# A change to a kernel

A Trainium2 kernel in Tile. Each change is traced through the code before it is run; then its result is given, and at the end why.

## The inputs

From the reference program:

~~~python
D_MODEL = 2048
BATCH = 1
SEQ = 256
DEPTH = 1
MEM_LEN = 256
CHUNK = 64
RET_HEADS = 4
RET_DK = 256
RET_DV = 256
GLA_HEADS = 4
GLA_DK = 128
GLA_DV = 256
GLA_LOWRANK = 16
GLA_TAU = 16.0
MIX_WIDTH = RET_HEADS * RET_DV + GLA_HEADS * GLA_DV
ROPE_BASE = 10000.0
MEM_HEADS = 4
MEM_HEAD_DIM = D_MODEL // MEM_HEADS
N_GROUPS = 4
EXPERTS_PER_GROUP = 8
N_EXPERTS = N_GROUPS * EXPERTS_PER_GROUP
EXPERT_FF = 512
FINE_TOP_K = 2
MOE_BLOCK = 128
LN_EPS = 1e-5
DEEPNORM_ALPHA = (2 * DEPTH) ** 0.25
DEEPNORM_BETA = (8 * DEPTH) ** -0.25
IN_SIZES = (RET_HEADS * RET_DK, RET_HEADS * RET_DK, RET_HEADS * RET_DV, RET_HEADS * RET_DV,
            GLA_HEADS * GLA_DK, GLA_HEADS * GLA_DK, GLA_HEADS * GLA_DV, GLA_HEADS * GLA_DV,
            GLA_LOWRANK)
IN_WIDTH = sum(IN_SIZES)
kernel_name = "hymba_retnet_gla_hmoe_deepnorm"
_drawn_inputs = setup_inputs
def setup_inputs(seed: int = 0) -> dict:
    key = jax.random.key(seed)
    ks = jax.random.split(key, 26)
    nrm = jax.random.normal
    L, D = DEPTH, D_MODEL
    offset = jax.random.randint(ks[2], (BATCH, 1), 0, 1024, dtype=jnp.int32)
    positions = offset + jnp.arange(SEQ, dtype=jnp.int32)[None, :]
    return {
        "x": nrm(ks[0], (BATCH, SEQ, D), jnp.float32),
        "mem": nrm(ks[1], (BATCH, MEM_LEN, D), jnp.float32),
        "positions": positions,
        "w_in": nrm(ks[3], (L, D, IN_WIDTH)) * D ** -0.5,
        "w_gla_a2": nrm(ks[4], (L, GLA_LOWRANK, GLA_HEADS * GLA_DK)) * GLA_LOWRANK ** -0.5,
        "b_gla_a": 0.1 * nrm(ks[5], (L, GLA_HEADS * GLA_DK)),
        "g_gla_norm": 1.0 + 0.02 * nrm(ks[6], (L, GLA_DV)),
        "w_mix_out": nrm(ks[7], (L, MIX_WIDTH, D)) * MIX_WIDTH ** -0.5 * DEEPNORM_BETA,
        "ln1_g": 1.0 + 0.02 * nrm(ks[8], (L, D)),
        "ln1_b": 0.02 * nrm(ks[9], (L, D)),
        "w_mq": nrm(ks[10], (L, D, D)) * D ** -0.5,
        "w_mk": nrm(ks[11], (L, D, D)) * D ** -0.5,
        "w_mv": nrm(ks[12], (L, D, D)) * D ** -0.5,
        "w_mo": nrm(ks[13], (L, D, D)) * D ** -0.5 * DEEPNORM_BETA,
        "ln2_g": 1.0 + 0.02 * nrm(ks[14], (L, D)),
        "ln2_b": 0.02 * nrm(ks[15], (L, D)),
        "w_route_group": nrm(ks[16], (L, D, N_GROUPS)) * D ** -0.5,
        "b_route_group": 0.01 * nrm(ks[17], (L, N_GROUPS)),
        "w_route_expert": nrm(ks[18], (L, D, N_EXPERTS)) * D ** -0.5,
        "b_route_expert": 0.01 * nrm(ks[19], (L, N_GROUPS, EXPERTS_PER_GROUP)),
        "w_exp_gate": nrm(ks[20], (L, N_EXPERTS, D, EXPERT_FF)) * D ** -0.5,
        "w_exp_up": nrm(ks[21], (L, N_EXPERTS, D, EXPERT_FF)) * D ** -0.5,
        "w_exp_down": nrm(ks[22], (L, N_EXPERTS, EXPERT_FF, D)) * EXPERT_FF ** -0.5 * DEEPNORM_BETA,
        "ln3_g": 1.0 + 0.02 * nrm(ks[23], (L, D)),
        "ln3_b": 0.02 * nrm(ks[24], (L, D)),
    }
def setup_inputs(seed=0):
    import zlib
    import numpy as np
    out = dict(_drawn_inputs(seed))
    spreads = {}
    factors = {'b_gla_a': 4.42,
     'g_gla_norm': 8.0,
     'b_route_group': 26.7,
     'b_route_expert': 13.577,
     'ln3_g': 8.314,
     'ln3_b': 8.186}
    for name, (base, spread) in spreads.items():
        noise = np.random.default_rng([zlib.crc32(name.encode()), seed]).standard_normal(out[name].shape)
        drawn = base * np.exp(spread * noise) if base else spread * noise
        out[name] = __import__('jax').numpy.asarray(drawn.astype(out[name].dtype))
    for name, factor in factors.items():
        out[name] = (out[name] * factor).astype(out[name].dtype)
    return out
~~~

## The kernel

This version passes the check below. Parts that the changes do not touch are left out, as marked.

~~~python
import math
from contextlib import ExitStack
import numpy as np
import concourse.bass as bass
import concourse.tile as tile
from concourse import mybir
from concourse.bass import ds
from concourse._compat import with_exitstack
F32 = mybir.dt.float32
F32R = mybir.dt.float32r
BF16 = mybir.dt.bfloat16
I32 = mybir.dt.int32
AF = mybir.ActivationFunctionType
OP = mybir.AluOpType
AX = mybir.AxisListType
PSUM = bass.MemoryType.PSUM
D = 2048
T = 256
EPS = 1e-5
ALPHA = 2.0 ** 0.25
NE = 32
# ... lines 22 to 37 stand in the diff
    return bass.AP(tensor=ap1d.tensor, offset=ap1d.offset + off, ap=[[0, parts], [1, n]])
@with_exitstack
def layer(ctx: ExitStack, tc: tile.TileContext, a, out):
# ... lines 41 to 53 stand in the diff
        return sm.tile(list(shape), dt, name=name, tag="s1", bufs=6)
    def s2(name, shape=(128, 2, T), dt=F32):
        return sm.tile(list(shape), dt, name=name, tag="s2", bufs=9)
    def acc_ps(shape=(128, 512)):
        return ps.tile(list(shape), F32, name="acc", tag="acc")
    def aux_ps(shape):
        return ps.tile(list(shape), F32, name="aux", tag="aux")
    mm = pe.matmul
    x2 = a["x"][0]
# ... lines 63 to 66 left out
    def dense_piece(w, c0, nk, ncol, k0):
        ap = a["w_dense"][len(pieces)].rearrange("p (k f) -> p k f", k=nk)
        specs.append((w, c0, nk, ncol, k0))
        def load():
            t = half([128, nk, ncol], name="wr")
            sp.dma_start(out=t, in_=ap)
            return t
        pieces.append((load, nk, ncol))
        return len(pieces) - 1
    def load_one():
        raws[st_["loaded"]] = pieces[st_["loaded"]][0]()
        st_["loaded"] += 1
    def pump():
# ... lines 80 to 87 stand in the diff
        xraws[i] = load()
        xs[kind] += n
        xs["loaded"] += 1
    def xpump(n=1000):
        while n and xs["loaded"] < len(xpieces):
            _, kind, c = xpieces[xs["loaded"]]
            if xs[kind] + c > lim[kind]:
# ... lines 95 to 97 left out
    def xtake(i):
        while xs["loaded"] <= i:
            xload_one()
        _, kind, n = xpieces[i]
        xs[kind] -= n
        t = xraws.pop(i)
        xpump()
        return t
    def ensure_split(n):
        while st_["split"] < min(n, len(pieces)):
            i = st_["split"]
            _, nk, ncol = pieces[i]
            while st_["loaded"] <= i:
                load_one()
            raw = raws.pop(i)
            hi = half([128, nk, ncol], F32R, name="wh")
            lo = half([128, nk, ncol], F32R, name="wl")
# ... lines 115 to 124 left out
    flags = set()
    def need(f):
        while f not in flags:
            yield False
    bgq2 = []
# ... lines 130 to 149 left out
    def l1_block(ids, xT, evac, nbg=1):
        accs = [acc_ps() for _ in range(2)]
        for q, i in enumerate(ids):
            hi, lo = get_split(i)
            for kc in range(2):
                K = 2 * q + kc
                xt = xT[K // 4][:, K % 4]
                for t in range(2):
                    xh, xl = xt[:, 0, t * 128:(t + 1) * 128], xt[:, 1, t * 128:(t + 1) * 128]
                    mm(accs[t], xh, hi[:, kc], start=(K == 0), stop=False)
                    mm(accs[t], xh, lo[:, kc], start=False, stop=False)
                    mm(accs[t], xl, hi[:, kc], start=False, stop=(K == 15))
            for _ in range(nbg):
                step()
        evac(accs)
    def l2_block(ids, xT, evac, nbg=1, pre=None):
        accs = [acc_ps() for _ in range(2)]
        for q, i in enumerate(ids):
            if pre is not None:
                pre(q)
            hi, lo = get_split(i)
# ... lines 171 to 185 left out
    def l2_sum(dst, acc, scale=None):
        t = s1("l2t")
        if scale is None:
            act.activation(t, acc[:, T:], AF.Copy)
            dve.tensor_tensor(dst, acc[:, :T], t, op=OP.add)
        else:
            act.activation(t, acc[:, T:], AF.Copy, scale=scale)
            dve.scalar_tensor_tensor(dst, acc[:, :T], scale, t, op0=OP.mult, op1=OP.add)
    def l1_ids(w, c0):
        return [dense_piece(w, c0, 2, 512, 2 * q) for q in range(8)]
# ... lines 196 to 202 stand in the diff
    causal = cB[:, 1792:2048]
    ustr = cp.tile([128, 128], BF16, name="ustr")
    pool.iota(ij, pattern=[[1, T]], base=0, channel_multiplier=-1, allow_small_or_imprecise_dtypes=True)
# ... lines 206 to 212 stand in the diff
    ones = cp.tile([128, 128], F32, name="ones")
    pool.memset(ones, 1.0)
# ... lines 215 to 218 left out
    ids = {}
# ... lines 220 to 251 left out
    def make_T(src, dst, affine=None):
        for q in range(8):
            p = aux_ps([128, 2, T])
            for k in range(2):
                kc = 2 * q + k
# ... lines 257 to 262 left out
            else:
                g, b = affine
                f = s2("fT")
                for k in range(2):
                    kc = 2 * q + k
                    act.activation(f[:, k], p[:, k], AF.Identity, scale=g[:, kc:kc + 1], bias=b[:, kc:kc + 1])
                act.activation(d[:, :, 0], f, AF.Copy)
# ... lines 270 to 276 stand in the diff
        dve.tensor_tensor(dst[:, :, 1], src, dst[:, :, 0].bitcast(F32), op=OP.subtract)
    xraw = []
    def load_x(q):
        t = half([128, 4, T], name="xr4")
        sp.dma_start(out=t, in_=a["x_T"][:, 4 * q:4 * q + 4])
        xraw.append(t)
    def first(q):
# ... lines 284 to 290 left out
                    split_x(xT[k][:, c:c + 2], xraw[k][:, c:c + 2])
                ensure_split(k + 1)
# ... lines 293 to 299 stand in the diff
    wa2 = cA[:, 1024:1536]
    bga = cA[:, 1536:2048]
    pool.memset(cA[:, 512:1536], 0.0)
# ... lines 303 to 311 left out
        sp.dma_start(out=wgl[:, :, :16], in_=a["w_gl"])
# ... lines 313 to 315 left out
        sp.dma_start(out=bga, in_=bcast_rows(a["b_gla_a"][0], 512))
        yield True
        sp.dma_start(out=pos_i, in_=bcast_rows(a["positions"][0], T))
        sp.dma_start(out=invf, in_=a["inv_freq"])
        sp.dma_start(out=gnb, in_=bcast_rows(a["g_gla_norm"][0], 256))
        flags.add("small")
        yield True
        sp.dma_start(out=ln2g, in_=a["ln2_g"].rearrange("l (p k) -> (l p) k", k=16))
        sp.dma_start(out=ln2b, in_=a["ln2_b"].rearrange("l (p k) -> (l p) k", k=16))
        yield True
        sp.dma_start(out=wr[:, :, 32:36], in_=a["w_route_group"][0].rearrange("(k p) f -> p k f", p=128))
        sp.dma_start(out=wr[:, :, 0:32], in_=a["w_route_expert"][0].rearrange("(k p) f -> p k f", p=128))
        yield True
        sp.dma_start(out=br[:, 32:36], in_=bcast_rows(a["b_route_group"][0], 4))
        sp.dma_start(out=br[:, 0:32], in_=bcast_rows(a["b_route_expert"][0].rearrange("g e -> (g e)"), 32))
# ... lines 331 to 333 left out
    def bg_consts():
# ... lines 335 to 374 left out
        for h in range(4):
            lg = float(np.log1p(-np.exp2(np.float32(-5.0 - h))).astype(np.float32))
            e = s1("dexp")
            act.activation(e, rel, AF.Exp, scale=lg)
            dve.scalar_tensor_tensor(Dm[:, h], e, 0.0625, causal, op0=OP.mult, op1=OP.mult)
# ... lines 380 to 386 stand in the diff
    rrs = cp.tile([128, 2, 8], F32, name="rrs")
    def bg_gla():
        yield from need("consts")
        pg = aux_ps([128, 512])
        for k in range(4):
            for j in range(4):
                K = 4 * j + k
                mm(pg[32 * j:32 * j + 32].rearrange("p (a b) -> p a b", a=2), wgl[:, K],
                   xT[K // 4][:, K % 4].bitcast(F32), start=(k == 0), stop=(k == 3))
        glr = s1("glr")
# ... lines 397 to 403 stand in the diff
            mm(pz, glr[:, t * 128:(t + 1) * 128], wa2, start=True, stop=True)
            dve.tensor_tensor(ex[:, t], pz, bga, op=OP.add)
# ... lines 406 to 409 left out
        act.activation(ex, ex, AF.Ln, bias=1.0)
        dve.tensor_tensor(la, la, ex, op=OP.subtract)
# ... lines 412 to 418 stand in the diff
            for k in range(2):
                h = 2 * hp + k
                mm(pb[:, k], la[:, 0, h * 128:(h + 1) * 128], causal, start=True, stop=False)
                mm(pb[:, k, 128:], la[:, 1, h * 128:(h + 1) * 128], causal[:, :128], start=False, stop=True)
            act.activation(gb[:, 2 * hp:2 * hp + 2], pb, AF.Copy)
# ... lines 424 to 432 stand in the diff
        Sc = s1("Sc", (128, 2, 4, 32))
        def scores(qs, ks, mi):
# ... lines 435 to 498 left out
        act.activation(S[2], p, AF.Copy)
# ... lines 500 to 506 stand in the diff
                for k in range(2):
                    h = 2 * hp + k
                    vs = slice(1024 + h * 256, 1024 + (h + 1) * 256)
                    if t == 0:
                        mm(po[:, k], S[0][:, h], vt[0][:, vs], start=True, stop=True)
                    else:
                        mm(po[:, k], S[2][:, h], vt[0][:, vs], start=True, stop=False)
# ... lines 514 to 605 left out
    bgq2.append(bg_small())
    bgq.append(bg_consts())
    bgq.append(bg_gla())
    for h in range(4):
        bgq.append(bg_ret(h))
    for h in range(2):
# ... lines 612 to 618 stand in the diff
    for b in range(2):
        l1_block(ids["rv", b], xT, ev_v(512 * b))
    for h in range(4):
        l2_block(ids["rk", h], xT, rotary(h, "k"))
        l2_block(ids["rq", h], xT, rotary(h, "q"))
# ... lines 624 to 630 stand in the diff
    def bg_memT():
        yield True
        yield True
        for q in range(8):
            split_x(memT[q // 2][:, 2 * (q % 2):2 * (q % 2) + 2], mtok[q // 4][:, 2 * (q % 4):2 * (q % 4) + 2])
            yield True
    bgq.append(bg_memT())
# ... lines 638 to 644 stand in the diff
        for i, n in enumerate(("ln1_g", "ln1_b", "ln2_g", "ln2_b")):
            sp.dma_start(out=lnr[16 * i:16 * i + 16], in_=a[n].rearrange("l (k p) -> (l k) p", p=128))
        yield True
        yield from make_T(rows(mixed), mT)
        pl = aux_ps([128, 64])
        pe.transpose(pl, lnr, ident[:64, :64])
        act.activation(lnT, pl, AF.Copy)
        yield True
    bgq.append(bg_mT())
    def ev_k(b):
# ... lines 655 to 666 stand in the diff
                act.activation(vm[t][:, 512 * b:512 * b + 512], accs[t], AF.Copy)
# ... lines 668 to 686 stand in the diff
    def ln_rstd(n=4):
# ... lines 688 to 692 left out
    def normalize(h):
        dve.scalar_tensor_tensor(nb1, lnmv[:, :, 0], -1.0, lnrs[:, :, 1], op0=OP.mult, op1=OP.mult)
# ... lines 695 to 703 stand in the diff
    def bg_h1T():
        yield True
        yield True
        yield from make_T(rows(h1), h1T, affine=(lnT[:, 0:16], lnT[:, 16:32]))
        flags.add("h1T")
# ... lines 709 to 721 left out
        for _ in range(5):
# ... lines 723 to 748 left out
    oT = {}
    ISC = 512.0 ** -0.5
    qTs = {}
    def ev_q(b):
        h, hf = divmod(b, 2)
        def evac(accs):
            if hf == 0:
                qTs[h] = [half([128, 4, T], F32R, name="qT") for _ in range(2)]
            for f in range(2):
                t = s1("qs")
                l2_sum(t, accs[f])
                hi, lo = (x[:, 2 * hf + f] for x in qTs[h])
                act.activation(hi, t, AF.Copy)
                dve.tensor_tensor(lo, t, hi.bitcast(F32), op=OP.subtract)
# ... lines 763 to 769 stand in the diff
            for f in range(4):
                i = 4 * h + f
                qh, ql = (x[:, f, t * 128:(t + 1) * 128] for x in q)
                kh, kl = (x[i // 8][:, i % 8] for x in (kH, kL))
# ... lines 774 to 788 left out
        pp = aux_ps([128, 2, T])
        for m in range(2):
            for t in range(2):
                pe.transpose(pp[:, m, t * 128:(t + 1) * 128], pr[:, t, m * 128:(m + 1) * 128], ident)
        pH, pL = s2("pH", dt=F32R), s2("pL", dt=F32R)
        act.activation(pH, pp, AF.Copy)
        dve.tensor_tensor(pL, pp, pH.bitcast(F32), op=OP.subtract)
# ... lines 796 to 802 stand in the diff
                i = 4 * h + 2 * fp + k
                for m in range(2):
                    vh, vl = (x[m][:, i * 128:(i + 1) * 128] for x in (vH, vL))
# ... lines 806 to 808 left out
            d = oT[h][:, 2 * fp:2 * fp + 2]
# ... lines 810 to 838 stand in the diff
        l2_block(ids["mq", b], h1T, ev_q(b))
        if b % 2:
            bgq.append(bg_att(b // 2))
    att = list(bgq)
    rt = ctx.enter_context(tc.tile_pool(name="rt", bufs=1))
    def r(shape, name):
        return rt.tile([128] + shape, F32, name=name)
# ... lines 846 to 854 left out
        sp.dma_start(out=lnrow[16 * i:16 * i + 16], in_=a[n].rearrange("l (k p) -> (l k) p", p=128))
# ... lines 856 to 884 left out
        dve.scalar_tensor_tensor(d, d, ALPHA, acc, op0=OP.mult, op1=OP.add)
    def mo_stats(t, c0, n):
        for c in range(c0, c0 + n, 256):
            dve.bn_stats(lnst[:, t, c // 256], h1[t][:, c:c + 256])
    par = []
    def bg_mo(c0, n, accs):
        for t in range(2):
            mo_evac(t, c0, n, accs[t])
            mo_stats(t, c0, n)
        yield True
# ... lines 895 to 915 stand in the diff
        def load():
            src = dn_rows(e)[:, k, c0:c0 + n]
            if kind == "s":
                ts = [s2("dn", (128, 512)) for _ in range(n // 512)]
# ... lines 920 to 960 stand in the diff
        step()
        for g in list(par):
            if next(g, None) is None:
# ... lines 964 to 970 stand in the diff
    def mo_piece(i, b, h, kp):
        hi, lo = get_split(i)
        for kc in range(2):
            xt = oT[h][:, 2 * kp + kc]
            K = 4 * h + 2 * kp + kc
            for t in range(2):
                xh, xl = xt[:, 0, t * 128:(t + 1) * 128], xt[:, 1, t * 128:(t + 1) * 128]
                mm(accs[b][t], xh, hi[:, kc], start=(K == 0), stop=False)
                mm(accs[b][t], xh, lo[:, kc], start=False, stop=False)
                mm(accs[b][t], xl, hi[:, kc], start=False, stop=(K == 15))
    for h in range(3):
        for kp in range(2):
            for b in range(3):
                mo_piece(ids["mo", h, b, kp], b, h, kp)
# ... lines 985 to 991 stand in the diff
            mo_piece(ids["mo", 3, b, kp], b, 3, kp)
            mo_step()
        par.append(bg_mo(512 * b, 512, accs[b]))
    pa = {b: [(aux_ps if b == 6 else acc_ps)([128, 256]) for _ in range(2)] for b in (6, 7)}
    for n, (b, q) in enumerate(MOQ):
        hi, lo = get_split(ids["mo", b][q])
        for kc in range(4):
            K = 4 * q + kc
            xt = oT[q][:, kc]
            for t in range(2):
                xh, xl = xt[:, 0, t * 128:(t + 1) * 128], xt[:, 1, t * 128:(t + 1) * 128]
# ... lines 1003 to 1011 stand in the diff
        if (b, q) == (6, 3):
            par.append(bg_mo(1536, 256, pa[6]))
# ... lines 1014 to 1020 stand in the diff
    h2 = h1
# ... lines 1022 to 1038 left out
    for _ in range(20):
# ... lines 1040 to 1063 left out
        dve.tensor_reduce(m, src, axis=AX.X, op=OP.max)
        dve.tensor_tensor(oh, src, bc(m[:, :, :, None], R5), op=OP.is_equal)
        dve.tensor_tensor(oh, oh, bc(desc[:, None, None, :], R5), op=OP.mult)
        dve.tensor_reduce(k, oh, axis=AX.X, op=OP.max)
# ... lines 1068 to 1082 left out
    for _ in range(4):
        mm(warm[:, :128], ident, ident, start=True, stop=True)
    rk1 = r([2, NE], "rk1")
    dve.scalar_tensor_tensor(rk1, prk, 1.0, A, op0=OP.add, op1=OP.mult)
    def onehot(dst, e0, n):
        dve.tensor_tensor(dst, bc(io1[:, None, None, :], [2, n, CAP]),
# ... lines 1089 to 1100 stand in the diff
        m = 4 if e0 else 2
        for q in range(16 // m):
            p = aux_ps([128, m, n * CAP])
# ... lines 1104 to 1106 left out
            for k in range(m):
                kc = m * q + k
# ... lines 1109 to 1115 left out
    for _ in range(3):
# ... lines 1117 to 1148 left out
        dve.tensor_reduce(cmx, pct, axis=AX.X, op=OP.max)
        dve.tensor_scalar(thr, thr, cmx, None, op0=OP.is_lt)
        dve.tensor_reduce(nov, thr, axis=AX.X, op=OP.add)
        dve.tensor_scalar(nit, nov, float(NE), None, op0=OP.mult)
        yield True
    def overflow():
        n = nc.values_load(nit[0:1, 0:1], min_val=0, max_val=8 * NE,
                           skip_runtime_bounds_check_because="a sum of eight comparisons times NE")
        with tc.If(n > 0):
            with tc.For_i(0, n, 1) as i:
# ... lines 1159 to 1180 left out
                for kc in range(16):
                    dve.tensor_scalar(ox[:, kc], px[:, kc], ln2g[:, kc:kc + 1], ln2b[:, kc:kc + 1],
                                      op0=OP.mult, op1=OP.add)
                pt = aux_ps([CAP, T])
                for t in range(2):
                    pe.transpose(pt[:, t * 128:(t + 1) * 128], oG[:, t], ident)
                oGT = s1("oGT", (CAP, T))
# ... lines 1188 to 1196 stand in the diff
                hh = sm.tile([128, 128], F32, name="ehh", tag="e", bufs=1)
                act.activation(hh, pgu[0], AF.Silu)
                dve.tensor_tensor(hh, pgu[1], hh, op=OP.mult)
                ph = aux_ps([128, 128])
                pe.transpose(ph, hh, ident)
                hht = sm.tile([128, 128], F32, name="eht", tag="et", bufs=1)
                act.activation(hht, ph, AF.Copy)
# ... lines 1204 to 1218 left out
    ov1 = r([CAP], "ov1")
    pool.iota(ov1, pattern=[[1, CAP]], base=1, channel_multiplier=0, allow_small_or_imprecise_dtypes=True)
    fo = []
    def row_bcast(i, c):
        p = aux_ps([128, 512])
        for k in range(4):
            r0 = 16 * i + 4 * c + k
# ... lines 1226 to 1232 stand in the diff
            for t in range(2):
                dve.scalar_tensor_tensor(fo[t][:, sl], h2[t][:, sl], ALPHA, g, op0=OP.mult, op1=OP.mult)
                dve.scalar_tensor_tensor(fo[t][:, sl], b, ALPHA, fo[t][:, sl], op0=OP.mult, op1=OP.add)
# ... lines 1236 to 1243 stand in the diff
        yield True
        odd = s1("odd", (6, 4))
        oi = odd[:, 0:1].bitcast(I32)
# ... lines 1247 to 1253 stand in the diff
        yield True
        for c in range(4):
            for i in range(2):
                act.activation(gb3[i][:, c * 512:c * 512 + 512], row_bcast(2 + i, c), AF.Copy)
            yield True
    ys, GT = {}, {}
# ... lines 1260 to 1287 left out
    LAST = NE - 1
    for e in range(NE):
        for x in batches[1:]:
            if x[0] == e + 2:
                bgq.append(gather(*x))
        while e not in xe:
# ... lines 1294 to 1303 stand in the diff
            overflow()
        if e == LAST - 2:
            bgq.append(bg_gb3())
        gu_ids, dn_ids = eids[e]
        pg = acc_ps([128, 256])
        if e == 1:
            bgq.append(bg_gates())
        for q in range(8):
# ... lines 1312 to 1322 stand in the diff
            if e or q > 3:
# ... lines 1324 to 1335 stand in the diff
        dve.tensor_tensor(hh, pg[:64], hh, op=OP.mult)
        step()
# ... lines 1338 to 1340 left out
        hht = sm.tile([128, 4, 32], F32, name="eht", tag="et", bufs=1)
        act.activation(hht.rearrange("p (a b) t -> p b a t", a=2), pt.rearrange("p b (a t) -> p b a t", a=2), AF.Copy)
# ... lines 1343 to 1345 left out
        py = acc_ps()
        n = 0
        for i in dn_ids:
            for w in xtake(i):
                k, j = divmod(n, 4)
# ... lines 1351 to 1357 stand in the diff
        if e % GB == GB - 1:
            bgq.append(combine(tuple(range(e - GB + 1, e + 1))))
        if e == LAST - 1:
            bgq.append(combine(tuple(range(LAST - LAST % GB, LAST))))
    drain()
    g3, b3, row3 = gb3
# ... lines 1364 to 1366 left out
    def down(i):
        c0, n = LASTC[i]
        py = acc_ps([128, n])
# ... lines 1370 to 1375 left out
    def finish(i):
        c0, n = LASTC[i]
# ... lines 1378 to 1407 left out
        sp.dma_start(out=out[0, t * 128:(t + 1) * 128, sl], in_=fo[t][:, sl])
# ... lines 1409 to 1417 left out
    for i, (t, c) in enumerate((t, c) for t in range(2) for c in range(3)):
        sl = slice(c * 512, (c + 1) * 512)
        p = acc_ps()
        mm(p, nbT[:, t * 128:(t + 1) * 128], row3[:, sl], start=True, stop=True)
        dve.scalar_tensor_tensor(fo[t][:, sl], fo[t][:, sl], lnrs[:, t, 1:2], p, op0=OP.mult, op1=OP.add)
        store(t, sl)
        if i == 1:
# ... lines 1425 to 1431 stand in the diff
    f = np.float32(10000.0) ** (-np.arange(half, dtype=np.float32) / np.float32(half))
    return {"inv_freq": f.astype(np.float32).reshape(128, 1)}
# ... lines 1434 to 1445 stand in the diff
    import concourse.bacc as bacc
    from concourse.bass_utils import run_bass_kernel_spmd
    nc = bacc.Bacc("TRN2", target_bir_lowering=False, num_devices=1, dynamic_dma_scratch_size=2048)
    arrays, aps = {}, {}
    inputs = {n: np.asarray(v) for n, v in inputs.items()}
    feed = {n: np.ascontiguousarray(inputs[n]) for n in _INS}
    feed.update(_consts())
# ... lines 1453 to 1460 left out
    for i, (w, c0, nk, n, k0) in enumerate(specs):
# ... lines 1462 to 1464 left out
~~~

## The check

Each version is built for the chip and then run in the instruction-level simulator with its race detector on. The run must end, and the outputs must be finite and agree with the reference within bounds. A version can fail by a data race, a semaphore race, a deadlock, NaN or inf, wrong values, a read of memory that it has not written, or a refusal by the build. The simulator fills memory that was never written with NaN and refuses most reads of bytes that still belong to an earlier tile. Tile gives a tile its slot at its first write; tiles of one tag take their slots in the order in which the code first writes them, while other ready work may be reordered; a deadlock over slots is found when the kernel is built. The race detector takes semaphore waits and drains, with what follows from them, as order. Queue order serves between TensorE's matmuls and transposes, except in the row-tile case below; on another engine it does not order a compute instruction's write after an earlier compute instruction's read, whatever the distance. It also counts as data races, when nothing orders them, two engines on one PSUM bank and 32-partition quadrant, reads included; two matmuls from different row tiles of one tiling mode into one bank and quadrant; and two Pool instructions in which different Q7 cores both read or both write the same 16 partitions, the cores being counted from each operand's start partition. A wait on an engine's compute instruction covers its earlier compute instructions. Most reads of SBUF or PSUM bytes last written under another tensor's name are refused, padding included.

## Change 1, to the kernel above

~~~diff
--- before.py
+++ after.py
@@ -22,16 +22,14 @@
 FF = 512
 CAP = 32
 FIRST = 32
-NU = 17
+NP = 8
+NQ = 3
 NH = 12
-NP = 3
-U1 = 9
-U2 = 7
-NSPLIT = 4
 ND = 272
 OVERFLOW = True
 MOQ = [(6, 0), (6, 1), (7, 0), (6, 2), (6, 3), (7, 1), (7, 2), (7, 3)]
 MOH = [4, 4, 4, 4, 5, 8, 10, 12]
+MOP = [5, 5, 5, 5, 5, 6, 6, 7]
 MOX = [0, 0, 1, 0, 0, 1, 9, 9]
 LASTC = [(0, 512), (512, 512), (1024, 512), (1536, 256), (1792, 256)]
 def bcast_rows(ap1d, n, off=0, parts=128):
@@ -41,13 +39,15 @@
     nc = tc.nc
     pe, act, dve, pool, sp = nc.tensor, nc.scalar, nc.vector, nc.gpsimd, nc.sync
     cp = ctx.enter_context(tc.tile_pool(name="cp", bufs=1))
-    up = ctx.enter_context(tc.tile_pool(name="up", bufs=NU))
+    pp = ctx.enter_context(tc.tile_pool(name="pp", bufs=NP))
     hp_ = tc.alloc_tile_pool(name="hp", bufs=NH, side="right")
     sm = ctx.enter_context(tc.tile_pool(name="sm", bufs=2))
     ps = ctx.enter_context(tc.tile_pool(name="ps", bufs=4, space=PSUM))
     ctx.enter_context(tc.manual_schedule())
-    def unit(shape, dt=F32, name="u"):
-        return up.tile(shape, dt, name=name, tag="u")
+    def pair(shape, dt=F32, name="p"):
+        return pp.tile(shape, dt, name=name, tag="p")
+    def single(shape, dt=F32, name="s8"):
+        return sm.tile(shape, dt, name=name, tag="s8", bufs=1)
     def half(shape, dt=F32, name="h"):
         return hp_.tile(shape, dt, name=name, tag="h")
     def s1(name, shape=(128, T), dt=F32):
@@ -80,8 +80,8 @@
         while st_["loaded"] < len(pieces) and st_["loaded"] - st_["split"] < st_["raw"]:
             load_one()
     xpieces, xraws = [], {}
-    xs = dict(loaded=0, u=0, h=0, s=0, p=0)
-    lim = dict(u=0, h=0, s=0, p=0)
+    xs = dict(loaded=0, h=0, s=0, p=0, q=0)
+    lim = dict(h=0, s=0, p=0, q=0)
     def xload_one():
         i = xs["loaded"]
         load, kind, n = xpieces[i]
@@ -196,7 +196,8 @@
     def l2_ids(w, c0):
         return [dense_piece(w, c0, 4, 256, 4 * q) for q in range(4)]
     ident = cp.tile([128, 128], F32, name="ident")
-    cB = unit([128, D], name="cB")
+    cBA = pair([128, 2, D], name="cBA")
+    cB, cA = cBA[:, 0], cBA[:, 1]
     sincos = cB[:, 0:512].rearrange("p (a b) -> p a b", a=2)
     Dm = cB[:, 512:1536].rearrange("p (h n) -> p h n", h=4)
     ij = cB[:, 1536:1792]
@@ -206,7 +207,7 @@
     dve.tensor_scalar(ident, ij[:, :128], 0.0, None, op0=OP.is_equal)
     dve.tensor_scalar(ustr, ij[:, :128], 0.0, None, op0=OP.is_gt)
     warm = aux_ps([128, 128])
-    for _ in range(6):
+    for _ in range(12):
         mm(warm, ident, ident, start=True, stop=True)
     eps_t = cp.tile([128, 1], F32, name="eps_t")
     pool.memset(eps_t, EPS)
@@ -270,7 +271,8 @@
                 dve.tensor_tensor(d[:, :, 1], f, d[:, :, 0].bitcast(F32), op=OP.subtract)
             yield True
     def split_T(name):
-        return [unit([128, 4, 2, T], F32R, name=f"{name}{i}") for i in range(4)]
+        ts = [pair([128, 2, 4, 2, T], F32R, name=f"{name}{i}") for i in range(2)]
+        return [t[:, i] for t in ts for i in range(2)]
     xT = split_T("xT")
     def split_x(dst, src):
         act.activation(dst[:, :, 0], src, AF.Copy)
@@ -293,7 +295,6 @@
         if q == 2:
             st_["raw"], st_["ahead"] = 2, 3
             pump()
-    cA = unit([128, D], name="cA")
     pos_i = cA[:, 0:T].bitcast(I32)
     gnb = cA[:, T:2 * T]
     wgl = cA[:, 512:1024].rearrange("p (k f) -> p k f", k=16)
@@ -380,7 +381,8 @@
             yield True
         flags.add("consts")
         yield True
-    gqk = unit([128, 2, 4, T], name="gqk")
+    gl0 = pair([128, 2, D], name="gqk")
+    gqk = gl0[:, 0].rearrange("p (a h t) -> p a h t", a=2, h=4)
     vt, mixed = [], []
     rstat = cp.tile([128, 2, 4, 2], F32, name="rstat")
     gss = cp.tile([128, 2, 4], F32, name="gss")
@@ -397,7 +399,7 @@
         l2_sum(glr, pg)
         yield True
         yield True
-        lx = unit([128, 2, 2, 512], name="lx")
+        lx = gl0[:, 1].rearrange("p (a t f) -> p a t f", a=2, t=2)
         la, ex = lx[:, 0], lx[:, 1]
         for t in range(2):
             pz = aux_ps([128, 512])
@@ -412,7 +414,8 @@
         yield True
         yield True
         yield True
-        gbE = unit([128, 2, 4, T], name="gbE")
+        gl1 = pair([128, 2, D], name="gbE")
+        gbE = gl1[:, 0].rearrange("p (a h t) -> p a h t", a=2, h=4)
         gb, E = gbE[:, 0], gbE[:, 1]
         for hp in range(2):
             pb = aux_ps([128, 2, T])
@@ -424,9 +427,10 @@
         yield True
         yield from need("gqk")
         gq, gk = gqk[:, 0], gqk[:, 1]
-        Sa = unit([128, 3, 4, 128], name="Sa")
+        Sa = gl1[:, 1, :1536].rearrange("p (c h n) -> p c h n", c=3, h=4)
         S = [Sa[:, c] for c in range(3)]
-        QK = [unit([128, 2, 4, T], name=f"QK{i}") for i in range(2)]
+        gl2 = pair([128, 2, 2, 4, T], name="QK")
+        QK = [gl2[:, i] for i in range(2)]
         QL = [t[:, 0] for t in QK]
         KL = [t[:, 1] for t in QK]
         levels = [1, 2, 4, 8, 16, 32, 64]
@@ -500,7 +504,8 @@
         yield True
         yield from need("gv")
         if not mixed:
-            mixed.extend(unit([128, D], name=f"mixed{t}") for t in range(2))
+            mx_ = pair([128, 2, D], name="mixed")
+            mixed.extend(mx_[:, t] for t in range(2))
         for hp in range(2):
             for t in range(2):
                 po = aux_ps([128, 2, 256])
@@ -612,7 +617,8 @@
         l2_block(ids["gq", h], xT, ev_gqk(0, h), nbg=h, pre=None if h else first)
         l2_block(ids["gk", h], xT, ev_gqk(1, h))
     flags.add("gqk")
-    vt.extend(unit([128, D], name=f"vt{t}") for t in range(2))
+    vt_ = pair([128, 2, D], name="vt")
+    vt.extend(vt_[:, t] for t in range(2))
     for b in range(2):
         l1_block(ids["gv", b], xT, ev_v(1024 + 512 * b))
     flags.add("gv")
@@ -624,7 +630,8 @@
         assert "gla" in flags
     for b in range(2):
         l1_block(ids["rg", b], xT, ev_gate(512 * b, False))
-    mtok = [unit([128, 8, T], name=f"mtok{t}") for t in range(2)]
+    mt_ = pair([128, 2, 8, T], name="mtok")
+    mtok = [mt_[:, t] for t in range(2)]
     for t in range(2):
         sp.dma_start(out=mtok[t], in_=a["mem_T"][:, 8 * t:8 * t + 8])
     memT = split_T("memT")
@@ -638,7 +645,8 @@
     for b in range(2):
         l1_block(ids["gg", b], xT, ev_gate(1024 + 512 * b, True))
     drain()
-    kT = [unit([128, 8, T], name=f"kT{i}") for i in range(2)]
+    kHL = [pair([128, 2, 8, T], F32R, name=f"k{i}") for i in range(2)]
+    kH, kL = ([x[:, i] for x in kHL] for i in range(2))
     mT = split_T("mT")
     def bg_mT():
         lnr = s1("lnr", (64, 128))
@@ -655,12 +663,17 @@
         def evac(accs):
             for f in range(2):
                 i = 2 * b + f
-                l2_sum(kT[i // 8][:, i % 8], accs[f])
+                t = s1("ks")
+                l2_sum(t, accs[f])
+                hi, lo = kH[i // 8][:, i % 8], kL[i // 8][:, i % 8]
+                act.activation(hi, t, AF.Copy)
+                dve.tensor_tensor(lo, t, hi.bitcast(F32), op=OP.subtract)
         return evac
     for b in range(8):
         l2_block(ids["mk", b], memT, ev_k(b))
     drain()
-    vm = [unit([128, D], name=f"vm{t}") for t in range(2)]
+    vm_ = pair([128, 2, D], name="vm")
+    vm = [vm_[:, t] for t in range(2)]
     def ev_vm(b):
         def evac(accs):
             for t in range(2):
@@ -668,19 +681,20 @@
         return evac
     for b in range(3):
         l1_block(ids["mv", b], memT, ev_vm(b))
-    h1 = [unit([128, D], name=f"h1_{t}") for t in range(2)]
+    h1_ = pair([128, 2, D], name="h1")
+    h1 = [h1_[:, t] for t in range(2)]
     lnst = cp.tile([128, 2, 8, 6], F32, name="lnst")
     lnmv = cp.tile([128, 2, 2], F32, name="lnmv")
     lnrs = cp.tile([128, 2, 2], F32, name="lnrs")
     def load_res(b):
-        xr = unit([128, 2, 1024], name="xr")
-        sp.dma_start(out=xr, in_=x2.rearrange("(t p) d -> p t d", p=128)[:, :, 1024 * b:1024 * b + 1024])
+        xr = half([128, 2, 512], name="xr")
+        sp.dma_start(out=xr, in_=x2.rearrange("(t p) d -> p t d", p=128)[:, :, 512 * b:512 * b + 512])
         return xr
     def ev_mix(b, xr):
         def evac(accs):
             for t in range(2):
                 d = h1[t][:, 512 * b:512 * b + 512]
-                dve.scalar_tensor_tensor(d, xr[:, t, (b % 2) * 512:(b % 2) * 512 + 512], ALPHA, accs[t],
+                dve.scalar_tensor_tensor(d, xr[:, t], ALPHA, accs[t],
                                          op0=OP.mult, op1=OP.add)
                 dve.bn_stats(lnst[:, t, b], d)
         return evac
@@ -695,9 +709,7 @@
         act.activation(h[1], h[1], AF.Identity, scale=lnrs[:, 1, 1:2], bias=nb1[:, 1:2])
         dve.tensor_scalar(h[0], h[0], lnmv[:, 0, 0:1], lnrs[:, 0, 1:2], op0=OP.subtract, op1=OP.mult)
     for b in range(4):
-        if b % 2 == 0:
-            xr = load_res(b // 2)
-        l1_block(ids["mix", b], mT, ev_mix(b, xr))
+        l1_block(ids["mix", b], mT, ev_mix(b, load_res(b)))
     ln_rstd()
     normalize(h1)
     h1T = split_T("h1T")
@@ -763,7 +775,6 @@
         return evac
     def bg_att(h):
         yield True
-        yield from need(("k", h // 2))
         q = qTs[h]
         p = aux_ps([128, 2, T])
         for t in range(2):
@@ -796,7 +807,9 @@
         yield True
         yield True
         yield from need("v")
-        oT[h] = unit([128, 4, 2, T], F32R, name="oT")
+        if h % 2 == 0:
+            o_ = pair([128, 2, 4, 2, T], F32R, name="oT")
+            oT[h], oT[h + 1] = o_[:, 0], o_[:, 1]
         for fp in range(2):
             po = aux_ps([128, 2, T])
             for k in range(2):
@@ -810,29 +823,19 @@
             act.activation(d[:, :, 0], po, AF.Copy)
             dve.tensor_tensor(d[:, :, 1], po, d[:, :, 0].bitcast(F32), op=OP.subtract)
             yield True
-    kH, kL, vH, vL = [], [], [], []
-    def split_unit(src, his, los, shape, name):
-        hi, lo = (unit(shape, F32R, name=name + x) for x in "HL")
-        his.append(hi)
-        los.append(lo)
-        f = [x.rearrange("p a b -> p (a b)") if len(shape) == 3 else x for x in (src, hi, lo)]
-        for c in range(0, D, 512):
-            x, xh, xl = (y[:, c:c + 512] for y in f)
-            act.activation(xh, x, AF.Copy)
-            pool.tensor_tensor(xl, x, xh.bitcast(F32), op=OP.subtract)
-            yield True
-    def bg_kv():
-        for n in range(2):
-            for _ in split_unit(kT[n], kH, kL, [128, 8, T], f"k{n}"):
+    vH, vL = [], []
+    def bg_v():
+        for t in range(2):
+            hl = pair([128, 2, D], F32R, name=f"v{t}")
+            vH.append(hl[:, 0])
+            vL.append(hl[:, 1])
+            for c in range(0, D, 512):
+                x, xh, xl = (y[:, c:c + 512] for y in (vm[t], hl[:, 0], hl[:, 1]))
+                act.activation(xh, x, AF.Copy)
+                pool.tensor_tensor(xl, x, xh.bitcast(F32), op=OP.subtract)
                 yield True
-                if n:
-                    yield True
-            flags.add(("k", n))
-            if n == 0:
-                for t in range(2):
-                    yield from split_unit(vm[t], vH, vL, [128, D], f"v{t}")
-                flags.add("v")
-    bgq2.append(bg_kv())
+        flags.add("v")
+    bgq2.append(bg_v())
     bgq2.append(bg_affine(h1, a["ln1_g"][0], a["ln1_b"][0]))
     st_["ahead"] = 2
     for b in range(8):
@@ -895,21 +898,26 @@
         if n == 512:
             yield True
         yield from bg_router(c0 // 128, n // 128)
-    wg, wu, wd = a["w_exp_gate"][0], a["w_exp_up"][0], a["w_exp_down"][0]
+    wd = a["w_exp_down"][0]
     eids = {}
     def xpiece(load, kind, n):
         xpieces.append((load, kind, n))
         return len(xpieces) - 1
-    def gu_piece(e, q, split=False):
+    wgu = a["w_gu"]
+    def gu_piece(e, q):
         def load():
-            src = (wg if q % 2 else wu)[e].rearrange("(p k) f -> p k f", k=16)
-            k0, n = 4 * (q // 2), 2 if split else 4
-            ts = [(half if split else unit)([128, n, FF], name="gu") for _ in range(4 // n)]
+            t = pair([128, 8, FF], name="gu")
+            sp.dma_start(out=t.rearrange("p k f -> p (k f)"), in_=wgu[e, q])
+            return [t[:, k] for k in range(8)]
+        return xpiece(load, "p", 1)
+    def gu_part(e, q, s):
+        def load():
+            ts = [half([128, 2, FF], name="gu") for _ in range(2)]
             for i, t in enumerate(ts):
-                sp.dma_start(out=t, in_=src[:, k0 + n * i:k0 + n * i + n])
-            return [t[:, k] for t in ts for k in range(n)]
-        return xpiece(load, *(("h", 2) if split else ("u", 1)))
-    pairs = []
+                c = 2048 * s + 1024 * i
+                sp.dma_start(out=t.rearrange("p k f -> p (k f)"), in_=wgu[e, q][:, c:c + 1024])
+            return [t[:, k] for t in ts for k in range(2)]
+        return xpiece(load, "h", 2)
     def dn_rows(e):
         return wd[e].rearrange("(p k) f -> p k f", k=4)
     def dn_piece(e, k, c0, n, kind):
@@ -920,41 +928,41 @@
                 for i, t in enumerate(ts):
                     sp.dma_start(out=t, in_=src[:, 512 * i:512 * i + 512])
                 return ts
-            t = (unit if kind == "u" else half)([128, n], name="dn")
+            t = half([128, n], name="dn")
             sp.dma_start(out=t, in_=src)
             return [t[:, c:c + 512] for c in range(0, n, 512)]
         return xpiece(load, kind, n // 512 if kind == "s" else 1)
-    def dn_pair(e, i):
+    qq = []
+    def dn_pair(e, i, kind="q"):
         def load():
-            t = pairs[0].tile([128, 2, D], F32, name="dp", tag="p")
+            t = pair([128, 2, D], name="dp") if kind == "p" else qq[0].tile([128, 2, D], F32, name="dp", tag="q")
             sp.dma_start(out=t, in_=dn_rows(e)[:, 2 * i:2 * i + 2])
             return [t[:, k, c:c + 512] for k in range(2) for c in range(0, D, 512)]
-        return xpiece(load, "p", 1)
+        return xpiece(load, kind, 1)
+    lastw = []
     def dn_cols(c0, n):
         def load():
-            t = unit([128, 4, n], name="dn")
-            sp.dma_start(out=t, in_=a["w_last"][:, 4 * c0:4 * c0 + 4 * n].rearrange("p (k f) -> p k f", k=4))
+            if c0 % 1024 == 0:
+                lastw.append(qq[0].tile([128, 4 * 1024], F32, name="dl", tag="q"))
+            c = c0 % 1024
+            t = lastw[-1][:, 4 * c:4 * c + 4 * n]
+            sp.dma_start(out=t, in_=a["w_last"][:, 4 * c0:4 * c0 + 4 * n])
+            t = t.rearrange("p (k f) -> p k f", k=4)
             return [t[:, k] for k in range(4)]
-        return xpiece(load, "u", 1)
-    early = []
-    for e in range(NE):
-        gu = [gu_piece(e, q, split=(e == 1 and q >= 8 - NSPLIT)) for q in range(len(early) if e == 1 else 0, 8)]
-        if e == NE - 1:
-            dn = [dn_cols(c0, n) for c0, n in LASTC]
-        elif e > 1:
-            dn = [dn_pair(e, i) for i in range(2)]
-        elif e:
-            gu = early + gu
-            dn = [dn_piece(e, 0, 0, D, "u"), dn_piece(e, 1, 0, 1024, "s"), dn_piece(e, 1, 1024, 1024, "s")]
-            dn += [dn_piece(e, k, 0, D, "u") for k in (2, 3)]
-        else:
-            dn = [dn_piece(e, 0, 0, D, "u")]
-            for n, (k, c) in enumerate((k, c) for k in range(1, 4) for c in range(2)):
-                if n == 5:
-                    early = [gu_piece(1, q) for q in range(2)]
-                dn.append(dn_piece(e, k, 1024 * c, 1024, "h" if n < 4 else "s"))
-        eids[e] = gu, dn
-    lim["u"] = NU - 10
+        return xpiece(load, "q", int(c0 % 1024 == 0))
+    g0 = [gu_piece(0, q) for q in range(4)]
+    d0 = [dn_piece(0, k, c, 1024, "h") for k in range(2) for c in (0, 1024)]
+    g1 = [gu_piece(1, 0)]
+    d0 += [dn_piece(0, k, c, 1024, "h") for k in range(2, 4) for c in (0, 1024)]
+    g1 += [gu_piece(1, 1)]
+    g13 = [gu_part(1, 3, s) for s in range(2)]
+    g1 += [gu_piece(1, 2), g13]
+    d1 = [dn_piece(1, k, c, n, "s") for k, c, n in ((0, 0, D), (1, 0, 1024), (1, 1024, 1024))] + [dn_pair(1, 1, "p")]
+    eids[0], eids[1] = (g0, d0), (g1, d1)
+    for e in range(2, NE):
+        gu = [gu_piece(e, q) for q in range(4)]
+        eids[e] = gu, [dn_cols(c0, n) for c0, n in LASTC] if e == NE - 1 else [dn_pair(e, i) for i in range(2)]
+    lim["p"] = 2
     nstep = 0
     def mo_step():
         nonlocal nstep
@@ -964,7 +972,7 @@
                 par.remove(g)
         nstep += 1
         if not bgq:
-            lim["u"] = max(lim["u"], NU - 6)
+            lim["p"] = max(lim["p"], 5)
         if nstep % (2 if nstep < 16 else 1) == 0:
             xpump(1)
     accs = [[acc_ps() for _ in range(2)], [acc_ps() for _ in range(2)], [aux_ps([128, 512]) for _ in range(2)]]
@@ -985,7 +993,7 @@
                 mo_step()
     drain(bgq)
     bgq.clear()
-    lim.update(u=NU - 6, h=4, s=4)
+    lim.update(p=5, h=4, s=4)
     assert "affine" in flags
     for b in range(3):
         for kp in range(2):
@@ -1003,9 +1011,7 @@
                 mm(pa[b][t], xh, hi[:, kc], start=(K == 0), stop=False)
                 mm(pa[b][t], xh, lo[:, kc], start=False, stop=False)
                 mm(pa[b][t], xl, hi[:, kc], start=False, stop=(K == 15))
-        if b == 7:
-            lim["u"] += 1
-        lim["h"] = MOH[n]
+        lim["p"], lim["h"] = MOP[n], MOH[n]
         xpump(MOX[n])
         if n < 7:
             mo_step()
@@ -1014,7 +1020,7 @@
             next(par[-1])
             act.activation(lnrs[:, 0, 0:1], eps_t, AF.Sqrt)
     pa = pa[7]
-    lim.update(u=NU - 3, h=NH, s=6)
+    lim.update(p=7, h=NH, s=6)
     xpump()
     drain()
     assert not any(next(g, False) for g in par)
@@ -1089,12 +1095,17 @@
                           bc(rk1[:, :, e0:e0 + n, None], [2, n, CAP]), op=OP.is_equal)
     GB = 4
     NB = NE // GB
-    batches = [(4 * b, 4) for b in range(NB)]
+    batches = [(0, 2), (2, 2)] + [(4 * b, 4) for b in range(1, NB)]
+    yz = {}
     xe = {}
+    xe0 = []
     def gather(e0, n):
         P = s1("P", (128, 2, n, CAP))
         onehot(P, e0, n)
-        t_ = unit([128, 16, n * CAP], name="xe")
+        if e0 == 0:
+            xe0.append(single([128, 16, 4 * CAP], name="xe"))
+        t_ = xe0[0] if e0 < 4 else yz[e0 // GB - 1][:, 1].rearrange("p (k s) -> p k s", k=16)
+        t_ = t_[:, :, (e0 % 4) * CAP:(e0 % 4) * CAP + n * CAP]
         for i in range(n):
             xe[e0 + i] = t_[:, :, i * CAP:(i + 1) * CAP]
         yield True
@@ -1188,9 +1199,10 @@
                 act.activation(oGT, pt, AF.Copy)
                 pgu = [acc_ps([128, 128]) for _ in range(2)]
                 for kc in range(16):
-                    for pg, ww in zip(pgu, (wg, wu)):
+                    for pg, c in zip(pgu, (2048, 0)):
                         w = s2("ow", (128, 512))
-                        pool.dma_start(out=w, in_=ww[ds(e, 1)].rearrange("o (p k) f -> p (o k) f", k=16)[:, kc])
+                        c += 512 * (kc % 4)
+                        pool.dma_start(out=w, in_=wgu[ds(e, 1)].rearrange("o q p f -> p (o q) f")[:, kc // 4, c:c + 512])
                         for j in range(4):
                             mm(pg[32 * j:32 * j + 32], ox[:, kc], w[:, 128 * j:128 * j + 128],
                                start=(kc == 0), stop=(kc == 15))
@@ -1226,7 +1238,8 @@
             mm(p[:, k * 128:(k + 1) * 128], ident[:64, r0:r0 + 1].to_broadcast([64, 128]), lnrow, start=True, stop=True)
         return p
     def bg_resid():
-        fo.extend(unit([128, D], name=f"fo{t}") for t in range(2))
+        fo_ = pair([128, 2, D], name="fo")
+        fo.extend(fo_[:, t] for t in range(2))
         for c in range(4):
             sl = slice(c * 512, c * 512 + 512)
             g, b = row_bcast(0, c), row_bcast(1, c)
@@ -1236,8 +1249,9 @@
             yield True
     gb3 = []
     def bg_gb3():
-        gb3.extend(unit([128, D], name=n) for n in ("g3", "b3"))
-        raw, r3 = unit([6, D], name="raw3"), unit([6, D], F32R, name="row3")
+        g_, r_ = pair([128, 2, D], name="gb3"), pair([6, 2, D], name="raw3")
+        gb3.extend(g_[:, i] for i in range(2))
+        raw, hi, r3 = r_[:, 0], r_[:, 1].bitcast(F32R), single([6, D], F32R, name="row3")
         gb3.append(r3)
         for i, k, n in ((0, 4, "ln3_g"), (4, 2, "ln3_b")):
             sp.dma_start(out=raw[i:i + k], in_=bcast_rows(a[n][0], D, parts=k))
@@ -1247,7 +1261,6 @@
         dve.tensor_scalar(oi, pi[:6, 1, 0:1], 1, None, op0=OP.bitwise_and)
         dve.tensor_copy(odd[:, 1:2], oi)
         dve.tensor_scalar(odd[:, 2:3], odd[:, 1:2], -2.0, 1.0, op0=OP.mult, op1=OP.add)
-        hi = unit([6, D], F32R, name="hi3")
         act.activation(hi, raw, AF.Copy)
         act.activation(raw, raw, AF.Copy, scale=odd[:, 1:2])
         dve.scalar_tensor_tensor(r3, hi.bitcast(F32), odd[:, 2:3], raw, op0=OP.mult, op1=OP.add)
@@ -1294,10 +1307,12 @@
             step()
         if e == LAST:
             bgq.append(slots((LAST,)))
+        if e == 0:
+            lim["p"] = 6
         if e == 2:
-            lim["u"] = U1
+            lim["p"] = 4
         if e == LAST - 4:
-            lim["u"] = U2
+            lim["p"] = 3
         if e == 3:
             bgq.append(bg_resid())
         if e == 5 and OVERFLOW:
@@ -1312,11 +1327,12 @@
             if e == 0 and 0 < q < 7:
                 next(first)
             if q % 2 == 0:
-                wup, wgate = xtake(gu_ids[q]), xtake(gu_ids[q + 1])
+                g = gu_ids[q // 2]
+                w8 = xtake(g[0]) + xtake(g[1]) if type(g) is list else xtake(g)
             for k in range(2 * (q % 2), 2 * (q % 2) + 2):
                 kc = 4 * (q // 2) + k
                 for j in range(4):
-                    w = (wup if j < 2 else wgate)[k].rearrange("p (f c) -> p f c", c=4)
+                    w = w8[k + 4 * (j // 2)].rearrange("p (f c) -> p f c", c=4)
                     mm(pg[32 * j:32 * j + 32].rearrange("p (f c) -> p f c", c=2), xe[e][:, kc],
                        w[:, :, 2 * (j % 2):2 * (j % 2) + 2],
                        start=(kc == 0), stop=(kc == 15))
@@ -1324,12 +1340,10 @@
                 step()
             if e == LAST and q < 4:
                 step()
-        if e == 0:
-            lim["u"] = NU - 5
         if e == 1:
             hp_.release()
-            pairs.append(ctx.enter_context(tc.tile_pool(name="pp", bufs=NP, side="right", reuse_waits="tile")))
-            lim["p"] = NP
+            qq.append(ctx.enter_context(tc.tile_pool(name="qq", bufs=NQ, side="right", reuse_waits="tile")))
+            lim["q"] = NQ
             xpump()
         hh = sm.tile([64, 256], F32, name="ehh", tag="e", bufs=1)
         act.activation(hh, pg[64:], AF.Silu)
@@ -1351,7 +1365,8 @@
                 mm(py[32 * j:32 * j + 32], hht[:, 32 * k:32 * k + 32], w, start=(k == 0), stop=(k == 3))
                 n += 1
         if e % GB == 0:
-            ys[e // GB] = unit([128, D], name="ys")
+            yz[e // GB] = pair([128, 2, D], name="yz")
+            ys[e // GB] = yz[e // GB][:, 0]
         for j in range(4):
             act.activation(ys[e // GB][32 * (e % GB):32 * (e % GB) + 32, 512 * j:512 * j + 512],
                            py[32 * j:32 * j + 32], AF.Copy)
@@ -1425,7 +1440,7 @@
             store(1, slice(1536, D))
     return specs
 _INS = ["x", "positions", "w_gla_a2", "b_gla_a", "g_gla_norm", "ln1_g", "ln1_b", "ln2_g", "ln2_b",
-        "w_route_group", "b_route_group", "w_route_expert", "b_route_expert", "w_exp_gate", "w_exp_up", "w_exp_down",
+        "w_route_group", "b_route_group", "w_route_expert", "b_route_expert", "w_exp_down",
         "ln3_g", "ln3_b"]
 def _consts():
     half = 128
@@ -1434,12 +1449,14 @@
 def _rows(m, c0, n, k0, nk):
     return m[128 * k0:128 * (k0 + nk), c0:c0 + n].reshape(nk, 128, n).transpose(1, 0, 2).reshape(128, nk * n)
 def _layout(inputs):
+    gate, up = (inputs[n][0].reshape(NE, 128, 4, 2048) for n in ("w_exp_gate", "w_exp_up"))
     last = inputs["w_exp_down"][0][NE - 1].reshape(128, 4, D)
     return {
         "x_T": _rows(inputs["x"][0].T, 0, T, 0, 16).reshape(128, 16, T),
         "mem_T": _rows(inputs["mem"][0].T, 0, T, 0, 16).reshape(128, 16, T),
         "w_gl": _rows(inputs["w_in"][0], 7168, 16, 0, 16).reshape(128, 16, 16),
         "w_last": np.concatenate([last[:, :, c:c + n].reshape(128, 4 * n) for c, n in LASTC], axis=1),
+        "w_gu": np.stack([up, gate], axis=3).transpose(0, 2, 1, 3, 4).reshape(NE, 4, 128, 4096),
         "w_dense": np.empty((ND, 128, 1024), np.float32),
     }
 def kernel(**inputs):
~~~

### Trace

**Step 1. Hunks in order.**
- Constants: `NP = 8`, `NQ = 3`, new `MOP`; `NU`, `U1`, `U2`, `NSPLIT` go.
- Pools: `up` (17 × 8 KiB, tag "u") becomes `pp` (8 × 16 KiB, tag "p"); `single`, tag "s8", bufs=1, is added in `sm`.
- `xs`/`lim`: kind "u" goes, "q" arrives.
- `cB`, `cA` become halves of `cBA`; the warm loop runs 12 times.
- `split_T` takes two pairs and returns four slices.
- `gqk`+`lx`, `gbE`+`Sa`, `QK`, `mixed`, `vt`, `mtok` become pairs.
- `kT` goes; `ev_k` writes `kH`, `kL` directly. `vm`, `h1` become pairs.
- `load_res` takes one `half` per 512 columns.
- `bg_att` loses `need(("k", ...))`; `oT` is a pair per two heads; `bg_v` replaces `bg_kv`.
- Expert gate and up weights come from a new DRAM `w_gu`; down weights from e = 2 on go into `qq`, the last expert's through `lastw`.
- Limits in the mo phase and expert loop; gather into `xe0` or `yz[..][:, 1]`.
- Overflow reads `wgu`; `fo`, `gb3`, `raw3`, `row3` move; `_INS` and `_layout` change.

**Step 2. Space.** Is there growth? Before: 17 × 8 = 136 KiB. After: 8 × 16 + 8 (s8) = 136 KiB. Right side: `half` is 12 × 4 = 48 KiB, and `qq` is 3 × 16 = 48 KiB, as the old 3 pairs. `xe0` is 16 × 128 × 4 B = 8 KiB, and `row3` is 2048 × 4 B = 8 KiB. The total does not move.

**Step 3. Slots up to the gates.** `cBA` 1, `xT` 2, `gl0`, `gl1`, `gl2`, `vt`, `mixed` make exactly 8. `mtok` would be the ninth. The code has `assert "gla" in flags` before it, so the three gla pairs have had their readers emitted: `cBA`, `xT` 2, `vt`, `mixed` = 5, then `mtok` 6, `memT` 8. No ninth tile is needed even if `cBA` lives on.

**Step 4. Slots in the memory phase.** After `drain()`: `mixed`, `memT` 2, `kHL` 2, `mT` 2 = 7. Once `mT` is made, `mixed` falls; `vm` makes 7 and `h1` 8. `h1T` (2) is written after the mix blocks, so `mT` 2 can go: 8. `bg_v` needs two pairs after `memT`: `kHL` 2, `vm`, `h1`, `h1T` 2, `v` 2 = 8. The fourth mv block stands in left-out lines; `bg_v` reads all of `vm`, as `bg_kv` did. The first `oT` pair comes after `need("v")`, when `vm` has been split: 8. The second, at head 2, comes when head 1 has finished with `kHL[0]` (`i // 8` with i = 4h + f is 0 for h = 0, 1): 8 even with `h1T` alive.

**Step 5. Direct kH, kL.** Who writes them before `bg_att` reads? `ev_k` does: `act.activation(hi, t, AF.Copy)` and `dve.tensor_tensor(lo, t, hi.bitcast(F32), ...)`, for i = 2b + f, b 0..7, so 0..15. The eight blocks are emitted before `drain()` and long before the first `bg_att`, so the removed `need` guards nothing now. `kH, kL = ([x[:, i] for x in kHL] for i in range(2))` yields two lists of two slices; `x[i // 8][:, i % 8]` fits. The local name `pp` in `bg_att` does not rebind the pool, since `pair` closes over the outer one.

**Step 6. load_res.** A `half` of [128, 2, 512] is 4 KiB. It lives through one l1 block. With raw 2 and ahead 3, `wr` 2 plus hi/lo of four pieces 8 plus `xr` 1 = 11 of 12. The index `xr[:, t]` now matches columns 512b. The exact lookahead in `get_split` is left out; the printed counts fit.

**Step 7. mo phase.** At `lim["p"] = 2`: `kHL[1]`, `h1`, `v` 2, `oT` 2, plus 2 = 8. After att ends, limit 5: `h1`, `oT` 2, 5 = 8. `MOP` gives 6 at n = 5, the entry (7, 1), the last use of heads 0 and 1: `h1`, one `oT`, 6 = 8. At n = 7: `h1` + 7 = 8. Exact each time.

**Step 8. Expert pieces 0 and 1.** p: g0 4 + g1 3 = 7. h: d0 8 + g13 2 × 2 = 12 = NH. s: 4 + 2 = 6, and the next 2 are refused by limit 6. The queue stops there until expert 1's down loop. At its `xtake(d1[0])`: the last s piece, the p `dn_pair` (1), e2's four (5), two q, e3's first (6). With `h1` and `yz[0]`: 8. Then `xtake` of that `dn_pair` drops p to 5 and pumps a ninth pair before the taken one's matmuls are emitted. Can this deadlock? The new DMA, on SP, waits for a pair to be released. The matmuls need `hht` and a `dn_pair` whose DMA is already queued ahead of it; nothing before their release needs a later SP instruction. Work on the other engines may go on past the blocked DMA, so no cycle forms. Next trip `e == 2` sets limit 4 and no pump follows until the count falls.

**Step 9. Middle and end trips.** Limit 4: `h1` 1, `fo` 1, two `yz`, 3 ahead, 1 taken = 8, and a ninth waits for the taken one's matmuls. `h1` is held until the last gather, queued at e = 26, has read it; an overlap with `yz[1]` at e = 4 waits only for matmuls already emitted. At e = 29, limit 3: `fo`, `yz[6]`, `yz[7]`, `raw3`, 2 ahead, 1 taken = 7, new one 8. `gb3` is first written after `row3` is built, when `raw3` is free. `row3` takes s8 after `xe0`, last read at e = 3.

**Step 10. Gather into yz.** (2, 2) starts at e = 0 into `xe0[:, :, 64:128]`; (4, 4) at e = 2 into `yz[0][:, 1]`, created at e = 0; (28, 4) at e = 26 into `yz[6]`, created at e = 24. Each is indexable. Does the gather end before use? `while e not in xe` guards only its start, but (2, 2) has four aux groups and the same two-expert lead as the others: at least four steps in e = 0 and eight in e = 1. `yz[7][:, 1]` is never written and never read.

**Step 11. Layout.** `np.stack([up, gate], axis=3)` gives (NE, 128, 4, 2, 2048); after transpose, row p of (e, q) is up k 0..3 then gate k 0..3. `w8[k + 4 * (j // 2)]` takes up for j < 2, as before. `gu_part` s = 0 covers 0:2048 (up), s = 1 gate, and the two lists concatenate to 8. Overflow pairs `pgu[0]`, which gets Silu, with c = 2048 (gate); 512·(kc % 4) and kc // 4 pick the right row.

**Step 12. lastw.** c0 0 opens a tile, 512 fills its second half; 1024 opens the next, 1536 and 1792 land at 4·512 and 4·768, ending at 4096. Loads run in order, so `lastw[-1]` is right. Counts 1, 0, 1, 0, 0 fit limit 3.

**Step 13. Operands.** `hi` as `r_[:, 1].bitcast(F32R)` is written by ScalarE and read back as F32 by VectorE; both are SBUF operands starting at partition 0. Nothing new touches PSUM, so no bank pairing changes.

**Step 14. Weighing.** No printed line gives a wrong index, an unwritten read or a slot cycle. The riskiest access is the ninth pair in Step 8; `hht` and the already queued `dn_pair` load close it, since those matmuls can run and release. Residual risk lies in left-out queue code. The forecast is that the version passes.

Verdict before the run: it passes the check (chance of passing: 80 in 100).

### Result

The version passed the check.

## Why change 1 passed

A near version deadlocked:

~~~text
DeadlockException: Deadlock detected!
Tile oT_5688 (needed by I-5702, InstActivation from kernel.py::818) is waiting for a slot of tag 'p' of pool 'pp' (bufs=8); all of that tag's slots are held by h1T0_5020, h1T1_5021, h1_4406, k0_5273, k1_5663, kT_3126, v0_5396, v1_5507.
If the tiles on a line above must be live at the same time, raise bufs= for their tag or give some of them another tag.
  line 1481, in kernel: with tile.TileContext(nc) as tc:
~~~

From that version to this one (the hunks that bear on the fault; 3 others are left out):

~~~diff
--- before.py
+++ after.py
@@ -646,6 +646,6 @@
         l1_block(ids["gg", b], xT, ev_gate(1024 + 512 * b, True))
     drain()
-    kT_ = pair([128, 2, 8, T], name="kT")
-    kT = [kT_[:, i] for i in range(2)]
+    kHL = [pair([128, 2, 8, T], F32R, name=f"k{i}") for i in range(2)]
+    kH, kL = ([x[:, i] for x in kHL] for i in range(2))
     mT = split_T("mT")
     def bg_mT():
@@ -664,5 +664,9 @@
             for f in range(2):
                 i = 2 * b + f
-                l2_sum(kT[i // 8][:, i % 8], accs[f])
+                t = s1("ks")
+                l2_sum(t, accs[f])
+                hi, lo = kH[i // 8][:, i % 8], kL[i // 8][:, i % 8]
+                act.activation(hi, t, AF.Copy)
+                dve.tensor_tensor(lo, t, hi.bitcast(F32), op=OP.subtract)
         return evac
     for b in range(8):
@@ -819,28 +824,17 @@
             dve.tensor_tensor(d[:, :, 1], po, d[:, :, 0].bitcast(F32), op=OP.subtract)
             yield True
-    kH, kL, vH, vL = [], [], [], []
-    def split_unit(src, his, los, shape, name):
-        hl = pair([128, 2] + shape[1:], F32R, name=name)
-        hi, lo = hl[:, 0], hl[:, 1]
-        his.append(hi)
-        los.append(lo)
-        f = [x.rearrange("p a b -> p (a b)") if len(shape) == 3 else x for x in (src, hi, lo)]
-        for c in range(0, D, 512):
-            x, xh, xl = (y[:, c:c + 512] for y in f)
-            act.activation(xh, x, AF.Copy)
-            pool.tensor_tensor(xl, x, xh.bitcast(F32), op=OP.subtract)
-            yield True
-    def bg_kv():
-        for n in range(2):
-            for _ in split_unit(kT[n], kH, kL, [128, 8, T], f"k{n}"):
+    vH, vL = [], []
+    def bg_v():
+        for t in range(2):
+            hl = pair([128, 2, D], F32R, name=f"v{t}")
+            vH.append(hl[:, 0])
+            vL.append(hl[:, 1])
+            for c in range(0, D, 512):
+                x, xh, xl = (y[:, c:c + 512] for y in (vm[t], hl[:, 0], hl[:, 1]))
+                act.activation(xh, x, AF.Copy)
+                pool.tensor_tensor(xl, x, xh.bitcast(F32), op=OP.subtract)
                 yield True
-                if n:
-                    yield True
-            flags.add(("k", n))
-            if n == 0:
-                for t in range(2):
-                    yield from split_unit(vm[t], vH, vL, [128, D], f"v{t}")
-                flags.add("v")
-    bgq2.append(bg_kv())
+        flags.add("v")
+    bgq2.append(bg_v())
     bgq2.append(bg_affine(h1, a["ln1_g"][0], a["ln1_b"][0]))
     st_["ahead"] = 2
~~~

The place where the near version broke is the first `oT` pair, one of several with no slot to spare. `NP = 8`, and at that moment `kHL` holds 2 slots, `h1` 1, `h1T` 2 (later mq blocks still read it) and `v0`, `v1` 2. That is 7, so `oT` takes the eighth.

It fits because `ev_k` splits each K block as it leaves PSUM: `act.activation(hi, t, AF.Copy)` and the subtraction into `lo`. The unsplit value lives only in `t = s1("ks")`, so no raw K pair occupies tag "p". `vm` is finished too, since `need("v")` precedes `oT`.

The near version kept `kT_ = pair(...)` and split it in `bg_kv`. That generator raised "v" after both V splits, but took the second K half only afterwards. Its message lists `h1T0`, `h1T1`, `h1`, `k0`, `k1`, `kT`, `v0`, `v1`: the same seven plus `kT`. The pair `k1` had been started, so `kT` likely still had split reads due behind the `oT` activation I-5702 in ScalarE order. The message names the holders, not that pending read.

The deciding rule comes from the message and the check: a tile needs a free slot of its tag at its first write, and a cycle is found at build time. The near version produced no program. The pass settles nothing about the chip.

The trace in hindsight. Step 4 decided it: `kHL` 2, `h1`, `h1T` 2, `v` 2 and `oT` make 8; the near message lists the first seven and `kT`, with `oT` waiting. Step 14 ranks Step 8's ninth pair as riskiest, whereas the near run broke at the place of Step 4; Step 8's own counts recount correctly.

Step 13 is false in "Nothing new touches PSUM": the warm loop goes from 6 to 12, so six added matmuls write `warm`. They are TensorE writes to the same tile, and the verdict stands.

Step 6's `half` count, the fourth mv block in Step 4 and the "gla" flag in Step 3 rested on left-out lines. The pass settles slot progress there for this build.

To carry over. When single tiles are merged into larger slots of one tag, list every live tile at each first write, and count a source as held until the last piece of its background split has finished.
